# A change to a kernel

A Trainium2 kernel in Tile. Each change is traced through the code before it is run; then its result is given, and at the end why.

## The inputs

From the reference program:

~~~python
D_MODEL = 1024
BATCH = 1
SEQ = 1024
DEPTH = 1
DEC_BATCH = 8
DEC_SEQ = 1
PAST_LEN = 8192
PAGE_SIZE = 128
LRU_WIDTH = D_MODEL
LRU_BLOCKS = 16
LRU_BLOCK = LRU_WIDTH // LRU_BLOCKS
CONV_W = 4
LRU_C = 8.0
N_HEADS = 16
N_KV = 4
HEAD_DIM = D_MODEL // N_HEADS
GROUP = N_HEADS // N_KV
WINDOW = 128
Q_W = N_HEADS * HEAD_DIM
KV_W = N_KV * HEAD_DIM
N_MEM = 256
N_XHEADS = 4
XHEAD_DIM = D_MODEL // N_XHEADS
XW = N_XHEADS * XHEAD_DIM
N_BRANCH = 3
D_FF = -(-8 * D_MODEL // (3 * 256)) * 256
LN_EPS = 1e-5
ALPHA = (2 * DEPTH) ** 0.25
BETA = (8 * DEPTH) ** -0.25
COL_WIDTHS = (LRU_WIDTH, LRU_WIDTH, Q_W, KV_W, KV_W, XW, N_BRANCH * D_MODEL)
SPLIT_IDX = [int(c) for c in np.cumsum(COL_WIDTHS)[:-1]]
IN_COLS = int(sum(COL_WIDTHS))
kernel_name = "hybrid_rglru_swa_memxattn_decode_step"
_drawn_inputs = setup_inputs
def setup_inputs(seed: int = 0) -> dict:
    key = jax.random.key(seed)
    ks = iter(jax.random.split(key, 40))
    nrm = lambda shape, s=1.0: jax.random.normal(next(ks), shape, jnp.float32) * s
    L = DEPTH
    a_init = jax.random.uniform(next(ks), (L, LRU_WIDTH), jnp.float32, 0.9, 0.999)
    return {
        "x_prompt": nrm((BATCH, SEQ, D_MODEL)),
        "x_sample": nrm((DEC_BATCH, DEC_SEQ, D_MODEL)),
        "state_conv": nrm((L, DEC_BATCH, CONV_W - 1, LRU_WIDTH)),
        "state_h": nrm((L, DEC_BATCH, LRU_WIDTH)),
        "cache_win_k": nrm((L, DEC_BATCH, WINDOW, N_KV, HEAD_DIM)),
        "cache_win_v": nrm((L, DEC_BATCH, WINDOW, N_KV, HEAD_DIM)),
        "cache_mem_k": nrm((L, DEC_BATCH, N_MEM, N_XHEADS, XHEAD_DIM)),
        "cache_mem_v": nrm((L, DEC_BATCH, N_MEM, N_XHEADS, XHEAD_DIM)),
        "mem_prompt": nrm((BATCH, N_MEM, D_MODEL)),
        "w_mem_kv": nrm((L, D_MODEL, 2 * XW), D_MODEL ** -0.5),
        "w_in": nrm((L, D_MODEL, IN_COLS), D_MODEL ** -0.5),
        "b_gates": nrm((L, N_BRANCH, D_MODEL), 0.02),
        "conv_w": nrm((L, CONV_W, LRU_WIDTH), CONV_W ** -0.5),
        "conv_b": nrm((L, LRU_WIDTH), 0.02),
        "lru_wa": nrm((L, LRU_BLOCKS, LRU_BLOCK, LRU_BLOCK), LRU_BLOCK ** -0.5),
        "lru_ba": nrm((L, LRU_WIDTH), 0.02),
        "lru_wx": nrm((L, LRU_BLOCKS, LRU_BLOCK, LRU_BLOCK), LRU_BLOCK ** -0.5),
        "lru_bx": nrm((L, LRU_WIDTH), 0.02),
        "lru_lambda": jnp.log(a_init) - jnp.log1p(-a_init),
        "sinks": nrm((L, N_HEADS), 0.5),
        "w_branch": nrm((L, N_BRANCH, D_MODEL, D_MODEL), D_MODEL ** -0.5),
        "w_out": nrm((L, D_MODEL, D_MODEL), BETA * D_MODEL ** -0.5),
        "ln1_g": 1.0 + nrm((L, D_MODEL), 0.02),
        "ln1_b": nrm((L, D_MODEL), 0.02),
        "w_gate_up": nrm((L, D_MODEL, 2 * D_FF), D_MODEL ** -0.5),
        "w_down": nrm((L, D_FF, D_MODEL), BETA * D_FF ** -0.5),
        "ln2_g": 1.0 + nrm((L, D_MODEL), 0.02),
        "ln2_b": nrm((L, D_MODEL), 0.02),
    }
def setup_inputs(seed=0):
    import zlib
    import numpy as np
    out = dict(_drawn_inputs(seed))
    spreads = {}
    factors = {'b_gates': 37.608,
     'lru_ba': 8.0,
     'lru_bx': 7.369,
     'sinks': 30.685,
     'ln1_g': 2.716,
     'ln1_b': 2.797,
     'ln2_g': 7.88,
     'ln2_b': 8.752}
    for name, (base, spread) in spreads.items():
        noise = np.random.default_rng([zlib.crc32(name.encode()), seed]).standard_normal(out[name].shape)
        drawn = base * np.exp(spread * noise) if base else spread * noise
        out[name] = __import__('jax').numpy.asarray(drawn.astype(out[name].dtype))
    for name, factor in factors.items():
        out[name] = (out[name] * factor).astype(out[name].dtype)
    return out
~~~

## The kernel

This version passes the check below. Parts that the changes do not touch are left out, as marked.

~~~python
import math
from collections import deque
from contextlib import ExitStack
from functools import partial
from itertools import chain
import concourse.bass as bass
import concourse.tile as tile
from concourse import mybir
F32 = mybir.dt.float32
F32R = mybir.dt.float32r
AF = mybir.ActivationFunctionType
ALU = mybir.AluOpType
AX = mybir.AxisListType
PSUM = bass.MemoryType.PSUM
DRAM = bass.MemoryType.DRAM
P = 128
D = 1024
KT = D // P
TP = 1024
NB = 8
T = TP + NB
CH = ((0, 384), (384, 384), (768, 264))
# ... lines 23 to 32 stand in the diff
QS = 272
UNITS = (
    ("xq", 0), ("lru", 0), ("gate", 0), ("xq", 1), ("lru", 1), ("gate", 1), ("xq", 2), ("lru", 2), ("gate", 2),
    ("xq", 3), ("lru", 3), ("gate", 3), ("k", 0), ("lru", 4), ("v", 0), ("q", 0), ("lru", 5), ("gate", 4),
# ... lines 37 to 42 stand in the diff
NEG = -1.0e30
GELU_C = math.sqrt(2.0 / math.pi)
GELU_A = math.sqrt(0.044715)
V_BG, V_CW, V_CB, V_BA, V_BX, V_LAM = 0, 24, 56, 64, 72, 80
V_G1, V_B1, V_G2, V_B2, V_SNK, V_SNKD, V_EPS, V_N = 88, 96, 104, 112, 120, 136, 137, 138
class Builder:
    def __init__(self, ctx, tc, io):
        self.nc = tc.nc
        self.tc = tc
        self.io = io
        self.ctx = ctx
    def slot(self, kind, c, name, which, n=None):
        tag = f"{kind}{c}"
        return self.slots[which].tile([P, n or CH[c][1]], F32R, tag=tag, name=name, bufs=8)
    def bank(self, tag, name):
        return self.psum.tile([P, 512], F32, tag=tag, name=name, bufs=BANKS[tag])
    def split(self, hi, lo, src):
        ins = self.nc.scalar.copy(hi, src).ins
        self.nc.vector.tensor_sub(lo, src, hi.bitcast(F32))
        return ins
    def split_scaled(self, hi, lo, src, scale):
        nc = self.nc
        nc.scalar.mul(hi, src, scale)
        nc.vector.scalar_tensor_tensor(lo, src, scale, hi.bitcast(F32), op0=ALU.mult, op1=ALU.subtract)
    def half_raw(self, src, n, name):
        r = self.wpool.tile([P, D // 2], F32, tag="raw", name=name, bufs=6)
        self.last_load = self.nc.sync.dma_start(r[:, :n], src).ins
        return r
# ... lines 71 to 73 left out
    def weights(self, src, n, name):
        out = []
        for e, o in enumerate(range(0, n, D // 2)):
            nh = min(D // 2, n - o)
            raw = self.half_raw(src[:, o:o + nh], nh, f"{name}r{e}_")
            hi, lo = self.half_pair(f"{name}{e}_")
            self.last_split = self.split(hi[:, :nh], lo[:, :nh], raw[:, :nh])
            out += [(hi[:, i:i + P], lo[:, i:i + P]) for i in range(0, nh, P)]
        return out
    def mm3(self, ps, terms, closes=True):
        nc = self.nc
        last = len(terms) - 1
        for i, ((sh, sl), (mh, ml)) in enumerate(terms):
            nc.tensor.matmul(ps, sh, mh, start=i == 0, stop=False)
            nc.tensor.matmul(ps, sh, ml, start=False, stop=False)
            self.last_mm = nc.tensor.matmul(ps, sl, mh, start=False, stop=closes and i == last).ins
    def mm_tile(self, w, act, c, name, tag="mm", nk=KT):
        n = CH[c][1]
        ps = self.bank(tag, name)
        self.mm3(ps[:, :n], [(w[k], act[k][c]) for k in range(nk)])
        return ps[:, :n]
    def load_branch(self, br, c):
        act = self.act.setdefault(br, [[None] * 3 for _ in range(KT)])
        t0, n = CH[c]
        for k in range(KT):
            hi, lo = (self.slot(e, c, f"b{br}{e}{k}_{c}", br == "s") for e in "HL")
            self.nc.sync.dma_start(lo.bitcast(F32), self.scr[br][:, k, t0:t0 + n])
            self.split(hi, lo, lo.bitcast(F32))
            act[k][c] = (hi, lo)
    def setup(self):
        nc, ctx, tc, io = self.nc, self.ctx, self.tc, self.io
        self.cst = ctx.enter_context(tc.tile_pool(name="cst", bufs=1))
        self.psum = ctx.enter_context(tc.tile_pool(name="psum", bufs=1, space=PSUM))
        self.dram = ctx.enter_context(tc.tile_pool(name="scr", bufs=1, space=DRAM))
        self.ident = self.cst.tile([P, P], F32, name="ident")
        self.ones = self.cst.tile([P, P], F32R, name="ones")
# ... lines 110 to 116 stand in the diff
        nc.sync.dma_start(self.ident, io["cst"][:, 0:P])
    def zt(self, name):
        return self.z.tile([P, T], F32, tag="z", name=name, bufs=9)
    def x_quarter(self, kh, th, p):
        t = self.zt(f"x{kh}{th}{p}")
        self.x_loaded = self.nc.sync.dma_start(t, self.io["xQ"][kh, 2 * th + p]).ins
        return t
    def combos(self, load, quarter):
        nc = self.nc
        ts = [[None] * 7, [None] * 7]
        for i in reversed(range(7)):
            for p in range(2):
                ts[p][i] = tuple(self.tp.tile([P, 4, QS], F32R, tag="t", name=f"t{e}{i}_{p}", bufs=28) for e in "hl")
        raw, t = [{}, {}], [{}, {}]
        def keep(i, p, src, sign=1.0):
            hi, lo = (a[:, :, :QN] for a in ts[p][i])
            src = src.rearrange("p (k n) -> p k n", k=4)
            if sign < 0:
                self.split_scaled(hi, lo, src, sign)
            else:
                self.split(hi, lo, src)
        def fetch(*where):
            for p in range(2):
                for kh, th in where:
                    raw[p][kh, th] = self.x_quarter(kh, th, p)
# ... lines 142 to 171 left out
    def fast_load(self, u, src0, src1):
        h = D // 2
        st = {"raw": [[None, None], [None, None]], "u": u}
        def load(*halves):
            for j, e in halves:
                src = (src0, src1)[j]
                st["raw"][j][e] = self.half_raw(src[:, e * h:(e + 1) * h], h, f"ur{u}_{j}{e}")
        st["load"] = load
        return st
    def fast_quarter(self, st, i):
        nc, ((a11, a12), (a21, a22)), u = self.nc, st["raw"], st["u"]
        if i in (1, 2, 4, 5):
            src = self.w1.tile([P, D // 2], F32, tag="sum", name=f"us{u}_{i}", bufs=3)
            a, b = {1: (a21, a22), 2: (st.get(1), a11), 4: (a11, a21), 5: (st.get(2), a12)}[i]
            nc.vector.tensor_add(src, a, b)
            st[i] = src
        else:
            src = {0: a11, 3: a12, 6: a22}[i]
        hi, lo = self.half_pair(f"u{u}_{i}")
        self.split(hi, lo, src)
        st["q", i] = hi, lo
    def fast_product(self, st, i, p, ts, ps, opens):
        nc = self.nc
        sh, sl = st["q", i]
        th, tl = ts[p][i]
        mm = partial(nc.tensor.matmul, ps, skip_group_check=not opens)
        for k in range(4):
            w, xh, xl = slice(k * P, (k + 1) * P), th[:, k, :QN], tl[:, k, :QN]
# ... lines 200 to 202 left out
    def fast_step(self, st, i, ts, finish):
        nc, u = self.nc, st["u"]
        cols = lambda th, p: slice(HT * th + QN * p, HT * th + QN * (p + 1))
        small = lambda tag, p: self.w1.tile([P, QN], F32, tag=tag, name=f"{tag}{u}_{p}", bufs=2)
# ... lines 207 to 224 left out
                nc.vector.tensor_add(st["za"][:, cols(0, p)], c, st["s", 0, p])
            elif i == 4:
                nc.vector.scalar_tensor_tensor(st["zb"][:, cols(1, p)], b, -1.0, st["s", 1, p], op0=ALU.mult,
                                               op1=ALU.subtract)
            elif i == 5:
                nc.vector.tensor_add(st["za"][:, cols(1, p)], d, st["s", 2, p])
# ... lines 231 to 240 left out
        nc, io, tc = self.nc, self.io, self.tc
# ... lines 242 to 246 left out
        self.side, self.pumped = (deque(), deque()), 0
        n = len(UNITS)
        finish = [Finish(self, kind, j) for kind, j in UNITS]
        st = {}
        def load(u):
            a, b = finish[u].rows
            st[u] = self.fast_load(u, io["win"][a], io["win"][b])
            if u:
                st[u]["load"]((0, 0), (0, 1), (1, 0), (1, 1))
# ... lines 256 to 262 left out
        todo = [(u, i) for u in range(n) for i in range(7)]
        ahead = 3
# ... lines 265 to 280 left out
        hi = self.zt(f"hi_{name}{m}")
        zp, hp = z[:, :TP], hi[:, :TP]
        nc.scalar.mul(hp.bitcast(F32R), zp, scale)
        nc.vector.scalar_tensor_tensor(zp.bitcast(F32R), zp, scale, hp, op0=ALU.mult, op1=ALU.subtract)
# ... lines 285 to 287 left out
        nc, io = self.nc, self.io
# ... lines 289 to 308 left out
        nc, io = self.nc, self.io
# ... lines 310 to 317 left out
        nc, io = self.nc, self.io
# ... lines 319 to 341 left out
        for tt, ps in enumerate(pv):
# ... lines 343 to 407 left out
        last = None
# ... lines 409 to 422 left out
    def win_load(self, kv):
        nc, ph = self.nc, self.ph
        rows = lambda i: slice((i % 2) * 64, (i % 2) * 64 + 64)
# ... lines 426 to 431 left out
            st = ph.tile([P, TP], F32R, tag="st", name=f"st{kv}_{g}", bufs=6)
# ... lines 433 to 438 left out
    def win_scores(self, kv, ops, b):
        nc = self.nc
        nk = 2 if b else 1
        n = nk * P
        k0 = max(b - 1, 0) * P
        msk = self.mask[:, 256 - n:]
        ks, q, _ = ops
        snk = self.nsnk[:, 4 * kv:4 * kv + 4]
        st = self.sm.tile([P, 12], F32, tag="bst", name=f"bst{kv}_{b}", bufs=4)
        p = self.ph.tile([P, 4, 257], F32, tag="p", name=f"bp{kv}_{b}", bufs=3)
        pg = [p[:, g, :n] for g in range(4)]
# ... lines 450 to 472 left out
    def win_values(self, kv, ops, b, pg):
        nc = self.nc
        nk, vs = len(range(max(b - 1, 0), b + 1)), ops[2]
# ... lines 476 to 486 left out
        for i in range(2):
            ob = self.ph.tile([64, 256], F32, tag="ob", name=f"bob{kv}_{b}_{i}", bufs=4)
            o = ov[:, i * 256:(i + 1) * 256]
            nc.scalar.copy(ob, o[64:128, :])
            nc.vector.tensor_add(ob, o[0:64, :], ob)
            dst = self.scr["s"][:, 2 * kv + i, b * P:(b + 1) * P].rearrange("(e d) t -> d e t", e=2)
            nc.sync.dma_start(dst, ob.rearrange("p (e t) -> p e t", e=2))
    def windows(self, fill):
        self.mask = self.ph.tile([P, 256], F32, tag="mask", name="mask", bufs=1)
        self.nc.sync.dma_start(self.mask, self.io["cst"][:, P:P + 256])
        nxt, last = self.win_load(0), None
        fill(2)
        for kv in range(4):
            ops = nxt
            for b in range(8):
                pg = self.win_scores(kv, ops, b)
                if last:
                    fill(1)
                    self.win_values(*last)
                last = kv, ops, b, pg
                if b == 4 and kv < 3:
                    nxt = self.win_load(kv + 1)
        fill(1)
        self.win_values(*last)
    def product(self, step, br, m, c, wb, gate):
        nc = self.nc
# ... lines 513 to 528 stand in the diff
        ops = {}
        for m, c in order:
            if m == 0 and (c or br != "s"):
                self.load_branch(br, c)
            if c == 0:
                gate = self.gp.tile([P, T], F32, tag="gate", name=f"gt{br}{m}", bufs=2)
                nc.sync.dma_start(gate, self.scr["g"][:, 8 * n_ + m, :])
                ops[m] = self.weights(self.io["wbr"][8 * n_ + m], D, f"wb{br}{m}"), gate
            self.product(step, br, m, c, *ops[m])
            yield
    def lru_consts(self):
        nc = self.nc
        lam = self.vec[:, V_LAM:V_LAM + KT]
# ... lines 542 to 544 left out
        e, z, z2, acc, t = (w[:, 24 + 8 * i:32 + 8 * i] for i in range(5))
        self.nsnk = self.cst.tile([P, 16], F32, name="nsnk")
        nc.vector.tensor_scalar_mul(self.nsnk, self.vec[:, V_SNK:V_SNK + 16], -1.0)
        self.hbg = self.cst.tile([P, 24], F32, name="hbg")
        nc.vector.tensor_scalar_mul(self.hbg, self.vec[:, V_BG:V_BG + 24], 0.5)
        nc.vector.tensor_scalar_mul(self.hba, self.vec[:, V_BA:V_BA + 8], 0.5)
        nc.vector.tensor_scalar_mul(self.hbx, self.vec[:, V_BX:V_BX + 8], 0.5)
        nc.vector.scalar_tensor_tensor(t, lam, -1.0, lam, op0=ALU.mult, op1=ALU.max)
        nc.scalar.activation(e, t, AF.Exp, scale=-1.0)
# ... lines 554 to 563 left out
        nc.vector.scalar_tensor_tensor(t, acc, 2.0, t, op0=ALU.mult, op1=ALU.add)
# ... lines 565 to 567 left out
    def lru_setup(self):
        self.scv = self.cst.tile([P, KT, 3, NB], F32, name="scv")
        self.scvo = self.cst.tile([P, KT, 3, NB], F32, name="scvo")
        self.sh = self.cst.tile([P, KT, NB], F32, name="sh")
# ... lines 572 to 578 left out
        nc, io = self.nc, self.io
# ... lines 580 to 583 left out
    def lru(self, m, xr, yr):
        nc, io, vec = self.nc, self.io, self.vec
# ... lines 586 to 591 left out
        nc.scalar.activation(xc, xr, AF.Identity, bias=col(V_CB), scale=cw[3])
# ... lines 593 to 601 left out
        wgh, wgl = (self.z.tile([P, 256], F32R, tag=f"wg{e}", name=f"wg{e}{m}", bufs=1) for e in "hl")
        self.split(wgh, wgl, wr)
        a, ti = self.zt(f"tr{m}"), self.zt(f"ti{m}")
        for c, (t0, n) in enumerate(THIRDS):
            xch, xcl = (self.z.tile([P, n], F32R, tag=f"xc{e}", name=f"xc{e}{m}_{c}", bufs=1) for e in "hl")
# ... lines 607 to 615 left out
        th = self.zt(f"th{m}")
        nc.scalar.activation(th, a, AF.Tanh, bias=sp2, scale=sp2)
        yield
        nc.scalar.activation(a, a, AF.Exp, bias=sp4n, scale=sp4n)
        yield
        sq = self.zt(f"sq{m}")
        nc.scalar.activation(sq, th, AF.Sqrt)
        stt(th, a, 1.0, th, op0=ALU.add, op1=ALU.mult)
        yield
        stt(sq, a, 1.0, sq, op0=ALU.add, op1=ALU.mult)
        nc.gpsimd.tensor_scalar(a, th, -1.0, 1.0, op0=ALU.mult, op1=ALU.add)
        yield
        stt(ti, ti, 0.5, sq, op0=ALU.mult, op1=ALU.mult)
# ... lines 629 to 636 left out
        nc.scalar.activation(g, yr, AF.Square, scale=GELU_A)
        yield
        stt(g, g, 1.0, yr, op0=ALU.add, op1=ALU.mult)
        nc.scalar.activation(g, g, AF.Tanh, scale=GELU_C)
# ... lines 641 to 643 left out
        stt(g, sq, 0.5, g, op0=ALU.mult, op1=ALU.mult)
# ... lines 645 to 647 left out
        rows = self.sm.tile([NB, 256], F32, tag="drow", name=f"drow_{name}{m0}", bufs=1)
        ps = self.bank("o", f"drt_{name}{m0}")
# ... lines 650 to 654 left out
        nc, io, ph = self.nc, self.io, self.dp
# ... lines 656 to 671 left out
        ps = self.bank("o", f"dct{h}")
# ... lines 673 to 675 left out
        st = self.sm.tile([P, 8], F32, tag="cst", name=f"dcst{h}", bufs=4)
# ... lines 677 to 708 left out
        nc, io, dp = self.nc, self.io, self.dp
        krow = dp.tile([NB, 256], F32, tag="krow", name="krow", bufs=1)
        ps = self.bank("mm", "dkt")
# ... lines 712 to 732 left out
    def dec_win_softmax(self):
        nc, dp = self.nc, self.dp
        ps = self.bank("mm", "dst")
        nc.tensor.transpose(ps[:, :P], self.dec_sc, self.ident)
        pr = dp.tile([P, P], F32, tag="dsp", name="dsp", bufs=1)
        st = self.sm.tile([P, 8], F32, tag="cst", name="dsst", bufs=4)
        snk = self.vec[:, V_SNKD:V_SNKD + 1]
# ... lines 740 to 742 left out
        nc.scalar.activation(pr, ps[:, :P], AF.Exp, bias=st[:, 0:1], scale=1.0, accum_out=st[:, 1:2])
        nc.scalar.activation(st[:, 2:3], snk, AF.Exp, bias=st[:, 0:1], scale=1.0)
# ... lines 745 to 747 left out
        ps = self.bank("mm", "dpt")
        nc.tensor.transpose(ps[:, :P], pr, self.ident)
        nc.scalar.copy(self.dec_sc, ps[:, :P])
    def dec_win_values(self):
        nc, io, dp = self.nc, self.io, self.dp
        out = self.bank("mm", "dso")[:, :P]
        for b in range(NB):
            vv = dp.tile([P, 256], F32, tag="dk", name=f"dsv{b}", bufs=2)
            nc.sync.dma_start(vv, io["cwv"][b])
            nc.sync.dma_start(vv[0:1, :], self.vd[b:b + 1, :])
            for j in range(2):
                o = slice(b * 16 + 8 * j, b * 16 + 8 * j + 8)
                nc.tensor.matmul(out[:, o], vv[:, j * P:(j + 1) * P], self.dec_sc[:, o], start=True, stop=True)
# ... lines 761 to 812 stand in the diff
        for m in range(KT):
            nc.vector.scalar_tensor_tensor(r[m], r[m], self.vec[:, gcol + m:gcol + m + 1], rs, op0=ALU.mult,
                                           op1=ALU.mult)
            emit(m, r[m])
    def norm_step(self):
        if self.norm is not None:
            with self.tc.issue_after(self.last_mm):
                next(self.norm, None)
# ... lines 821 to 835 stand in the diff
            if m == 1:
                nc.vector.tensor_add(s1, r[0], r[1])
            elif m:
                nc.vector.tensor_add(s1, s1, r[m])
            if m:
                nc.gpsimd.tensor_add(s2, s2, sq)
        for m in range(KT):
            ps = product(m, last=m < LATE)
            if m in NORM_AT:
                self.norm_step()
# ... lines 846 to 854 stand in the diff
                with self.tc.issue_after(self.last_mm):
                    c0 = self.bank("o", "c0")[:, :n]
# ... lines 857 to 863 stand in the diff
        nc.tensor.matmul(e1, ones, s1, start=True, stop=False)
# ... lines 865 to 871 stand in the diff
        nc.scalar.activation(rs, rs, AF.Sqrt, bias=self.vec[:, V_EPS:V_EPS + 1])
        for m in range(KT):
            (nc.vector if m < 3 else nc.gpsimd).tensor_sub(r[m], r[m], mu)
        nc.vector.reciprocal(rs, rs)
        self.norm_step()
# ... lines 877 to 993 stand in the diff
                        next(jobs, None)
                with pool("ph1") as self.ph, pool("dp2") as self.dp:
# ... lines 996 to 1010 stand in the diff
        base, step = {"xq": (28, 1), "q": (16, 1), "k": (24, 1), "v": (26, 1), "gate": (36, 1), "lru": (0, 8)}[kind]
        first = base + (j if kind == "lru" else 2 * j)
        self.rows = first, first + step
    def late(self, dst, ps):
        nc, b = self.b.nc, self.b
        if self.kind == "gate":
            m = 2 * self.j + 1
            nc.scalar.activation(dst, ps, AF.Tanh, bias=b.hbg[:, m:m + 1], scale=-0.5)
        else:
            nc.scalar.mul(dst, ps, -1.0)
    def done(self, za, zb):
        nc, b, io, j = self.b.nc, self.b, self.b.io, self.j
        if self.kind == "gate":
            for z, m in ((za, 2 * j), (zb[:, HT:], 2 * j + 1)):
                nc.scalar.activation(z, z, AF.Tanh, bias=b.hbg[:, m:m + 1], scale=0.5)
            for e, z in enumerate((za, zb)):
                nc.sync.dma_start(b.scr["g"][:, 2 * j + e, :], z)
        elif self.kind == "lru":
            b.side[0].append(b.lru(j, za, zb))
        elif self.kind == "v":
            b.side[0].append(b.v_rows((za, zb)))
        else:
            scale = {"xq": 1.0 / 16.0, "q": 0.125, "k": 1.0}[self.kind]
            sign = -1.0 if self.kind == "q" else 1.0
# ... lines 1035 to 1054 left out
def _pack(i):
# ... lines 1056 to 1062 left out
    def cols(v):
# ... lines 1064 to 1074 left out
    o["wbr"] = np.concatenate([mtiles(f["w_branch"][0, n]) for n in range(3)], axis=0)
    o["wout"] = mtiles(f["w_out"][0])
    o["wgu"] = mtiles(f["w_gate_up"][0])
    o["wdn"] = mtiles(f["w_down"][0])
# ... lines 1079 to 1113 left out
    return tuple(np.ascontiguousarray(a) for a in outs)
def _program():
    import concourse.bacc as bacc
    nc = bacc.Bacc("TRN2", target_bir_lowering=False, num_devices=1, dynamic_dma_scratch_size=1024)
    io = {n: nc.dram_tensor(n, s, F32, kind="ExternalInput").ap() for n, s in _INS.items()}
    io.update({n: nc.dram_tensor(n, s, F32, kind="ExternalOutput").ap() for n, s in _OUTS.items()})
# ... lines 1120 to 1128 left out
~~~

## The check

Each version is built for the chip and then run in the instruction-level simulator with its race detector on. The run must end, and the outputs must be finite and agree with the reference within bounds. A version can fail by a data race, a semaphore race, a deadlock, NaN or inf, wrong values, a read of memory that it has not written, or a refusal by the build. The simulator fills memory that was never written with NaN and refuses most reads of bytes that still belong to an earlier tile. Tile gives a tile its slot at its first write; tiles of one tag take their slots in the order in which the code first writes them, while other ready work may be reordered; a deadlock over slots is found when the kernel is built. The race detector takes semaphore waits and drains, with what follows from them, as order. Queue order serves between TensorE's matmuls and transposes, except in the row-tile case below; on another engine it does not order a compute instruction's write after an earlier compute instruction's read, whatever the distance. It also counts as data races, when nothing orders them, two engines on one PSUM bank and 32-partition quadrant, reads included; two matmuls from different row tiles of one tiling mode into one bank and quadrant; and two Pool instructions in which different Q7 cores both read or both write the same 16 partitions, the cores being counted from each operand's start partition. A wait on an engine's compute instruction covers its earlier compute instructions. Most reads of SBUF or PSUM bytes last written under another tensor's name are refused, padding included.

## Change 1, to the kernel above

~~~diff
--- before.py
+++ after.py
@@ -23,10 +23,9 @@
 NM = 256
 NF = 22
 DEC_AT = (1, 2, 4)
-FPARTS = ((0, 8), (8, 7), (15, 7))
+FIRST = 6
 NORM_AT = (0, 3)
 LATE = 4
-LAST_CH = ((0, 0, 384), (1, 0, 384), (2, 0, 264))
 BANKS = {"mm": 3, "s": 2, "t": 2, "o": 1}
 HT = T // 2
 QN = T // 4
@@ -37,6 +36,8 @@
     ("q", 1), ("lru", 6), ("gate", 5), ("q", 2), ("lru", 7), ("gate", 6), ("q", 3), ("gate", 7), ("gate", 8),
     ("gate", 9), ("gate", 10), ("gate", 11),
 )
+GROUPS = 2
+ENTRIES = ((0, (0,)), (1, (0,)), (0, (1,)), (1, (1,))) + tuple((f, (0, 1)) for f in range(2, NF))
 THIRDS = ((0, 344), (344, 344), (688, 344))
 ALPHA = 2.0 ** 0.25
 LN_EPS = 1e-5
@@ -110,7 +111,7 @@
         self.vec = self.cst.tile([P, V_N], F32, name="vec")
         nc.vector.memset(self.ones.bitcast(F32), 1.0 / D)
         self.shift = self.cst.tile([P, P], F32R, name="shift")
-        nc.vector.memset(self.shift.bitcast(F32), -2.0 / 256)
+        nc.vector.memset(self.shift.bitcast(F32), -1.0 / 256)
     def load_consts(self):
         nc, io = self.nc, self.io
         nc.sync.dma_start(self.vec, io["vec"])
@@ -513,16 +514,17 @@
         t0, n = CH[c]
         ps = self.mm_tile(wb, self.act[br], c, f"br{br}{m}_{c}")
         t = gate[:, t0:t0 + n]
-        dst = self.M[m][:, t0:t0 + n]
-        if step == 0:
-            nc.vector.scalar_tensor_tensor(dst, t, 1.0, ps, op0=ALU.add, op1=ALU.mult)
-            return
-        nc.vector.scalar_tensor_tensor(t, t, 1.0, ps, op0=ALU.add, op1=ALU.mult)
-        nc.vector.tensor_add(dst, dst, t)
-        if step == 2:
-            hi, lo = (self.slot(e, c, f"m{e}{m}_{c}", 0) for e in "HL")
-            self.split(hi, lo, dst)
-            self.merged[m][c] = (hi, lo)
+        if step:
+            nc.vector.scalar_tensor_tensor(t, t, 1.0, ps, op0=ALU.add, op1=ALU.mult)
+        for g in range(GROUPS):
+            a, b = max(t0, g * HT), min(t0 + n, (g + 1) * HT)
+            if a >= b:
+                continue
+            dst = self.H[g][:, m, a - g * HT:b - g * HT]
+            if step:
+                nc.vector.tensor_add(dst, dst, gate[:, a:b])
+            else:
+                nc.vector.scalar_tensor_tensor(dst, gate[:, a:b], 1.0, ps[:, a - t0:b - t0], op0=ALU.add, op1=ALU.mult)
     def branch(self, step, br):
         nc, n_ = self.nc, "asc".index(br)
         order = [(m, c) for c in range(3) for m in range(2)] + [(m, c) for m in range(2, KT) for c in range(3)]
@@ -761,52 +763,108 @@
         res = dp.tile([P, KT, NB], F32, tag="dout", name="dout", bufs=1)
         self.dec_heads(res, out.rearrange("p (b j e g) -> p b j e g", b=NB, j=2, e=2), False)
         nc.sync.dma_start(self.scr["s"][:, :, TP:T], res)
-    def resident(self, src, nk, name, which):
-        nc = self.nc
-        raws = [self.half_raw(src[:, o:min(o + 512, nk * P)], min(512, nk * P - o), f"{name}r{o}")
-                for o in range(0, nk * P, 512)]
+    def wide(self, name):
+        return self.arena.tile([P, HT], F32R, tag="u", name=name, bufs=56)
+    def temp(self, name):
+        return self.late.tile([P, HT], F32, tag="w", name=name, bufs=7)
+    def fetched(self, name):
+        return self.late.tile([P, HT], F32, tag="x", name=name, bufs=2)
+    def load_rows(self, src, name):
+        hi, lo = self.wide(f"{name}h"), self.wide(f"{name}l")
+        self.nc.sync.dma_start(lo.bitcast(F32), src)
+        self.split(hi, lo, lo.bitcast(F32))
+        return hi, lo
+    def streamed(self, src, nk, acts, pss):
+        nc = self.nc
+        for k0 in range(0, nk, 4):
+            n = min(4, nk - k0)
+            w = self.weights(src[:, k0 * P:(k0 + n) * P], n * P, f"sw{self.seq()}_")
+            for c, ps in enumerate(pss):
+                for j, (sh, sl) in enumerate(w):
+                    k = k0 + j
+                    mh, ml = acts[k][c]
+                    nc.tensor.matmul(ps, sh, mh, start=k == 0, stop=False)
+                    nc.tensor.matmul(ps, sh, ml, start=False, stop=False)
+                    self.last_mm = nc.tensor.matmul(ps, sl, mh, start=False, stop=self.closes and k == nk - 1).ins
+    def seq(self):
+        self.count += 1
+        return self.count
+    def pieces(self, pair):
+        return [tuple(a[:, c * QN:(c + 1) * QN] for a in pair) for c in range(2)]
+    def branch_group(self, g):
+        nc, io = self.nc, self.io
+        cols = slice(g * HT, (g + 1) * HT)
+        acts = [self.pieces(self.load_rows(self.scr["s"][:, k, cols], f"bs{g}_{k}")) for k in range(KT)]
+        merged = []
+        for m in range(KT):
+            gate = self.fetched(f"gts{g}_{m}")
+            nc.sync.dma_start(gate, self.scr["g"][:, 8 + m, cols])
+            pss = [self.bank("mm", f"brs{g}_{m}_{c}")[:, :QN] for c in range(2)]
+            self.streamed(io["wbr"][8 + m], KT, acts, pss)
+            if m in NORM_AT:
+                self.norm_step()
+            for c, ps in enumerate(pss):
+                t = gate[:, c * QN:(c + 1) * QN]
+                nc.vector.scalar_tensor_tensor(t, t, 1.0, ps, op0=ALU.add, op1=ALU.mult)
+            dst = self.H[g][:, m, :]
+            (nc.gpsimd if m < 6 else nc.vector).tensor_add(dst, dst, gate)
+            hi, lo = self.wide(f"mh{g}_{m}"), self.wide(f"ml{g}_{m}")
+            self.split(hi, lo, dst)
+            merged.append(self.pieces((hi, lo)))
+        return merged
+    def out_group(self, g, merged, between):
+        nc, io = self.nc, self.io
+        cols = slice(g * HT, (g + 1) * HT)
+        rs = [self.H[g][:, m, :] for m in range(KT)]
+        s1 = self.temp(f"o1s{g}")
+        for m in range(KT):
+            xr = self.fetched(f"xres{g}_{m}")
+            nc.sync.dma_start(xr, io["xT"][:, m, cols])
+            nc.scalar.mul(xr, xr, ALPHA)
+            pss = [self.bank("mm", f"op{g}_{m}_{c}")[:, :QN] for c in range(2)]
+            self.streamed(io["wout"][m], KT, merged, pss)
+            for c, ps in enumerate(pss):
+                o = slice(c * QN, (c + 1) * QN)
+                nc.vector.scalar_tensor_tensor(rs[m][:, o], ps, 0.5, xr[:, o], op0=ALU.mult, op1=ALU.add)
+            self.add_up(s1, rs, m, nc.gpsimd if m < 6 else nc.vector)
+            between(m)
+        def emit(m, v):
+            nc.scalar.activation(v, v, AF.Identity, bias=self.vec[:, V_B1 + m:V_B1 + m + 1])
+        self.norm_start(self.layer_norm(rs, s1, V_G1, emit, f"n1{g}"))
+    def add_up(self, s1, rs, m, eng):
+        if m == 1:
+            eng.tensor_add(s1, rs[0], rs[1])
+        elif m > 1:
+            eng.tensor_add(s1, s1, rs[m])
+    def col_mean(self, s, n, name):
+        nc = self.nc
+        hi, lo = (self.late.tile([P, HT], F32R, tag=f"l{e}", name=f"{name}{e}", bufs=1)[:, :n] for e in "hl")
+        self.split(hi, lo, s)
         out = []
-        for c in range(3):
-            k0, k1 = 3 * c, min(3 * c + 3, nk)
-            n = (k1 - k0) * P
-            hi, lo = (self.slot(e, c, f"{name}{e}{c}", which, n) for e in "HL")
-            for e, raw in enumerate(raws):
-                a, b = max(k0, 4 * e), min(k1, 4 * e + 4)
-                if a < b:
-                    o = slice((a - k0) * P, (b - k0) * P)
-                    self.split(hi[:, o], lo[:, o], raw[:, (a - 4 * e) * P:(b - 4 * e) * P])
-            out += [(hi[:, i * P:(i + 1) * P], lo[:, i * P:(i + 1) * P]) for i in range(k1 - k0)]
+        for c in range(0, n, QN):
+            ps = self.bank("ot"[c // QN], f"{name}p{c}")[:, :QN]
+            nc.tensor.matmul(ps, self.ones, hi[:, c:c + QN], start=True, stop=False)
+            nc.tensor.matmul(ps, self.ones, lo[:, c:c + QN], start=False, stop=True)
+            out.append((slice(c, c + QN), ps))
         return out
-    def mm_res(self, w, act, c, name, tag="mm"):
-        n = CH[c][1]
-        ps = self.bank(tag, name)
-        self.mm3(ps[:, :n], [(w[k], act[k][c]) for k in range(len(w))])
-        return ps[:, :n]
-    def col_mean(self, s, n, name):
-        nc = self.nc
-        hi = self.ph.tile([P, 384], F32R, tag="lh", name=f"{name}h", bufs=1)[:, :n]
-        lo = self.ph.tile([P, 384], F32R, tag="ll", name=f"{name}l", bufs=1)[:, :n]
-        self.split(hi, lo, s)
-        ps = self.bank("o", f"{name}p")[:, :n]
-        nc.tensor.matmul(ps, self.ones, hi, start=True, stop=False)
-        nc.tensor.matmul(ps, self.ones, lo, start=False, stop=True)
-        return ps
-    def layer_norm(self, c, r, s1, gcol, emit, name, late=False):
-        nc, ph = self.nc, self.ph
+    def layer_norm(self, r, s1, gcol, emit, name, late=False):
+        nc = self.nc
         n = r[0].shape[1]
         yield
-        mu = self.col_mean(s1, n, f"{name}mu{c}")
-        s2 = ph.tile([P, 384], F32, tag="s2", name=f"{name}s2{c}", bufs=1)[:, :n]
+        mu = self.temp(f"{name}mu")[:, :n]
+        for o, ps in self.col_mean(s1, n, f"{name}m"):
+            nc.scalar.copy(mu[:, o], ps)
+        s2 = self.temp(f"{name}s2")[:, :n]
         for m in range(KT):
             nc.vector.tensor_sub(r[m], r[m], mu)
-            sq = s2 if m == 0 else ph.tile([P, 384], F32, tag="sq", name=f"{name}sq{c}_{m}", bufs=2)[:, :n]
+            sq = s2 if m == 0 else self.temp(f"{name}sq{m}")[:, :n]
             nc.scalar.activation(sq, r[m], AF.Square)
             if m:
                 nc.vector.tensor_add(s2, s2, sq)
         yield
-        var = self.col_mean(s2, n, f"{name}va{c}")
-        rs = ph.tile([P, 384], F32, tag="rs", name=f"{name}rs{c}", bufs=1)[:, :n]
-        nc.scalar.activation(rs, var, AF.Sqrt, bias=self.vec[:, V_EPS:V_EPS + 1])
+        rs = self.temp(f"{name}rs")[:, :n]
+        for o, ps in self.col_mean(s2, n, f"{name}v"):
+            nc.scalar.activation(rs[:, o], ps, AF.Sqrt, bias=self.vec[:, V_EPS:V_EPS + 1])
         if late:
             yield
         nc.vector.reciprocal(rs, rs)
@@ -821,15 +879,183 @@
     def norm_start(self, norm):
         self.norm = norm
         next(norm)
+    def h_combos(self, p):
+        nc = self.nc
+        out = self.ht[p] = [[] for _ in range(7)]
+        x = lambda kh, th, j: self.H[p][:, 4 * kh + 2 * j:4 * kh + 2 * j + 2, th * QN:(th + 1) * QN]
+        t3 = lambda t: t.rearrange("p (k n) -> p k n", k=2)
+        def keep(i, src, sign=1.0):
+            hi, lo = (self.wide(f"h{e}{p}_{i}_{len(out[i])}") for e in "hl")
+            (self.split if sign > 0 else partial(self.split_scaled, scale=sign))(t3(hi), t3(lo), src)
+            out[i].append((hi, lo))
+        def combine(op, name, a, b, eng):
+            t = t3(self.temp(f"{name}{p}"))
+            eng.tensor_tensor(t, a, b, op)
+            return t
+        t2 = [None] * 2
+        d = [None] * 2
+        for j in range(2):
+            keep(0, x(0, 0, j))
+        for j in range(2):
+            keep(1, combine(ALU.subtract, f"t1{j}", x(0, 0, j), x(0, 1, j), nc.gpsimd))
+            yield
+        for j in range(2):
+            d[j] = combine(ALU.subtract, f"t3{j}", x(1, 1, j), x(0, 1, j), nc.vector)
+            t2[j] = combine(ALU.add, f"t2{j}", d[j], x(0, 0, j), nc.vector)
+            keep(2, t2[j], -1.0)
+            yield
+        for j in range(2):
+            keep(3, x(1, 0, j))
+        yield
+        for j in range(2):
+            keep(4, d[j])
+        yield
+        for j in range(2):
+            keep(5, x(1, 1, j))
+        yield
+        for j in range(2):
+            keep(6, combine(ALU.subtract, f"t4{j}", t2[j], x(1, 0, j), nc.gpsimd))
+    def ffn_step(self, st, i, ps_of, names):
+        nc, f = self.nc, st["u"]
+        small = lambda tag, p: self.late.tile([P, QN], F32, tag=tag, name=f"{tag}{names}_{p}", bufs=2)
+        lo_, hi_ = slice(0, QN), slice(QN, HT)
+        for p in ps_of:
+            if i == 0:
+                st["b", p] = self.bank("mm", f"fb{names}_{p}")[:, :QN]
+            elif i == 1:
+                st["d", p] = self.bank("t", f"fd{names}_{p}")[:, :QN]
+            elif i == 3:
+                st["c", p] = self.bank("s", f"fc{names}_{p}")[:, :QN]
+                st["za", p] = self.temp(f"fza{names}_{p}")
+            b, c, d = st.get(("b", p)), st.get(("c", p)), st.get(("d", p))
+            ps = {0: b, 1: d, 2: b, 3: c, 4: b, 5: d, 6: b}[i]
+            opens = i in (0, 1, 3)
+            sh, sl = st["q", i]
+            mm = partial(nc.tensor.matmul, ps, skip_group_check=not opens)
+            for k in range(4):
+                w, o = slice(k * P, (k + 1) * P), slice((k % 2) * QN, (k % 2 + 1) * QN)
+                xh, xl = (a[:, o] for a in self.ht[p][i][k // 2])
+                mm(sh[:, w], xh, start=opens and k == 0, stop=False)
+                mm(sh[:, w], xl, start=False, stop=False)
+                self.last_mm = mm(sl[:, w], xh, start=False, stop=k == 3).ins
+            za = st.get(("za", p))
+            if i in (0, 1, 2):
+                st["s", i, p] = small(("p1s", "p5s", "u2s")[i], p)
+                if i == 1:
+                    nc.scalar.mul(st["s", i, p], ps, 0.5)
+                else:
+                    nc.scalar.copy(st["s", i, p], ps)
+            elif i == 3:
+                nc.vector.tensor_add(za[:, lo_], c, st["s", 0, p])
+            elif i == 4:
+                st["zb", p] = small("zb", p)
+                nc.vector.scalar_tensor_tensor(st["zb", p], b, -0.5, st["s", 1, p], op0=ALU.mult, op1=ALU.subtract)
+            elif i == 5:
+                nc.vector.tensor_add(za[:, hi_], d, st["s", 2, p])
+                t = st["t", p] = self.temp(f"ft{names}_{p}")
+                nc.scalar.activation(t, za, AF.Tanh, scale=0.5)
+                nc.vector.scalar_tensor_tensor(t, t, 1.0, za, op0=ALU.add, op1=ALU.mult)
+                nc.vector.tensor_mul(t[:, hi_], t[:, hi_], st["zb", p])
+            else:
+                t = st["t", p]
+                nc.vector.scalar_tensor_tensor(t[:, lo_], b, -0.5, t[:, lo_], op0=ALU.mult, op1=ALU.mult)
+                nc.sync.dma_start(self.scr["f"][:, f, p * HT:(p + 1) * HT], t)
+    def gate_up(self):
+        io = self.io
+        n = len(ENTRIES)
+        st = {}
+        def load(e):
+            f = ENTRIES[e][0]
+            st[e] = self.fast_load(f, io["wgu"][f], io["wgu"][NF + f])
+            st[e]["load"]((0, 0), (0, 1), (1, 0), (1, 1))
+        load(0)
+        todo = [(e, i) for e in range(n) for i in range(7)]
+        ahead = 3
+        for v, j in todo[:ahead]:
+            self.fast_quarter(st[v], j)
+        rows = [[None] * 2 for _ in range(NF)]
+        wanted = deque((k, g) for g in range(2) for k in range(FIRST))
+        for k, (e, i) in enumerate(todo):
+            if i == 1 and e + 1 < n:
+                load(e + 1)
+            if k + ahead < len(todo):
+                v, j = todo[k + ahead]
+                self.fast_quarter(st[v], j)
+            self.ffn_step(st[e], i, ENTRIES[e][1], str(e))
+            if e == 0 and i in NORM_AT:
+                self.norm_step()
+            if (e, i) == (0, 4):
+                for _ in self.h_combos(1):
+                    pass
+            if e == n - 1 and i < 6:
+                for _ in range(2):
+                    r, g = wanted.popleft()
+                    rows[r][g] = self.down_rows(r, g)
+            if i == 6:
+                del st[e]
+        return rows
+    def down_rows(self, f, g):
+        return self.pieces(self.load_rows(self.scr["f"][:, f, g * HT:(g + 1) * HT], f"fg{f}_{g}"))
+    def down(self, rows):
+        nc, io = self.nc, self.io
+        self.norm = None
+        def accumulate(m, f0, f1, quarters, first, tag):
+            pss = [self.bank(tag[c % len(tag)], f"d{f0}_{m}_{q}")[:, :QN] for c, q in enumerate(quarters)]
+            acts = [[rows[f][q // 2][q % 2] for q in quarters] for f in range(f0, f1)]
+            self.streamed(io["wdn"][m][:, f0 * P:f1 * P], f1 - f0, acts, pss)
+            for q, ps in zip(quarters, pss):
+                a = self.H[q // 2][:, m, (q % 2) * QN:(q % 2 + 1) * QN]
+                if first:
+                    nc.vector.scalar_tensor_tensor(a, a, ALPHA, ps, op0=ALU.mult, op1=ALU.add)
+                else:
+                    nc.vector.tensor_add(a, a, ps)
+        pending = deque((f, g) for g in range(2) for f in range(FIRST, NF))
+        def fetch(n):
+            for _ in range(n):
+                if pending:
+                    f, g = pending.popleft()
+                    rows[f][g] = self.down_rows(f, g)
+        for m in range(KT):
+            fetch(2)
+            accumulate(m, 0, FIRST, (0, 1, 2, 3), True, ("mm", "s"))
+        s1 = self.temp("o2s0")
+        rs = [self.H[0][:, m, :] for m in range(KT)]
+        def emitter(t0, n):
+            def emit(m, v, scale=1.0):
+                nc.scalar.activation(v, v, AF.Identity, bias=self.vec[:, V_B2 + m:V_B2 + m + 1], scale=scale)
+                nc.sync.dma_start(io["o_y"][:, m, t0:t0 + n], v)
+            return emit
+        for m in range(KT):
+            fetch(2)
+            accumulate(m, FIRST, NF, (0, 1), False, ("mm", "s"))
+            self.add_up(s1, rs, m, nc.gpsimd if m < 6 else nc.vector)
+        fetch(len(pending))
+        self.norm_start(self.layer_norm(rs, s1, V_G2, emitter(0, HT), "n20"))
+        rs = [self.H[1][:, m, :QN] for m in range(KT)]
+        s1 = self.temp("o2s1")[:, :QN]
+        for m in range(KT):
+            accumulate(m, FIRST, NF, (2,), False, (("mm", "s")[m % 2],))
+            if m in NORM_AT:
+                self.norm_step()
+            self.add_up(s1, rs, m, nc.vector)
+        self.norm_start(self.layer_norm(rs, s1, V_G2, emitter(HT, QN), "n21", True))
+        rs = [self.H[1][:, m, QN:] for m in range(KT)]
+        def product(m, last=True):
+            ps = self.bank(("mm", "s")[m % 2], f"dl{m}")[:, :QN]
+            self.closes = last
+            self.streamed(io["wdn"][m][:, FIRST * P:], NF - FIRST, [[rows[f][1][1]] for f in range(FIRST, NF)], [ps])
+            self.closes = True
+            return ps
+        self.last_layer_norm(QN, rs, product, V_G2, emitter(HT + QN, QN))
     def last_layer_norm(self, n, r, product, gcol, emit):
-        nc, ph = self.nc, self.ph
+        nc = self.nc
         ones = self.ones.bitcast(F32)
-        tile_ = lambda tag, name, bufs, dt=F32: ph.tile([P, 384], dt, tag=tag, name=name, bufs=bufs)[:, :n]
-        s1, s2 = tile_("s1", "ls1", 1), tile_("s2", "ls2", 1)
-        hi, lo = (ph.tile([P, n], F32R, tag=f"c0{e}", name=f"c0{e}", bufs=1) for e in "hl")
+        tile_ = lambda name: self.temp(name)[:, :n]
+        s1, s2 = tile_("ls1"), tile_("ls2")
+        hi, lo = (self.late.tile([P, n], F32R, tag=f"c0{e}", name=f"c0{e}", bufs=1) for e in "hl")
         e1, e2 = self.bank("t", "le1")[:, :n], self.bank("t", "le2")[:, :n]
         def account(m):
-            sq = s2 if m == 0 else tile_("sq", f"lsq{m}", 2)
+            sq = s2 if m == 0 else tile_(f"lsq{m}")
             nc.scalar.activation(sq, r[m], AF.Square)
             if m == 7:
                 return sq
@@ -846,9 +1072,9 @@
             if m >= LATE:
                 nc.tensor.matmul(ps, self.shift, hi, start=False, stop=False)
                 nc.tensor.matmul(ps, self.shift, lo, start=False, stop=True)
-            nc.vector.scalar_tensor_tensor(r[m], ps, 0.5, r[m], op0=ALU.mult, op1=ALU.add)
+            nc.vector.tensor_add(r[m], ps, r[m])
             if m == 1:
-                s = tile_("xres", "lc0", 3)
+                s = tile_("lc0")
                 nc.vector.tensor_add(s, r[0], r[1])
                 self.split(hi, lo, s)
             elif m == LATE - 1:
@@ -857,7 +1083,7 @@
                     nc.tensor.matmul(c0, self.shift, hi, start=True, stop=False)
                     nc.tensor.matmul(c0, self.shift, lo, start=False, stop=True)
                 for k in range(LATE):
-                    nc.vector.scalar_tensor_tensor(r[k], c0, 0.5, r[k], op0=ALU.mult, op1=ALU.add)
+                    nc.vector.tensor_add(r[k], c0, r[k])
                     account(k)
             elif m >= LATE:
                 sq = account(m)
@@ -865,7 +1091,7 @@
         nc.tensor.matmul(e2, ones, s2, start=True, stop=False)
         nc.tensor.matmul(e1, ones, r[7], start=False, stop=True)
         nc.tensor.matmul(e2, ones, sq, start=False, stop=True)
-        mu, rs = tile_("xres", "lmu", 3), tile_("gt", "lrs", 3)
+        mu, rs = tile_("lmu"), tile_("lrs")
         nc.scalar.activation(rs, e1, AF.Square)
         nc.scalar.copy(mu, e1)
         nc.vector.tensor_sub(rs, e2, rs)
@@ -877,117 +1103,26 @@
         for m in range(KT):
             nc.vector.tensor_mul(r[m], r[m], rs)
             emit(m, r[m], self.vec[:, gcol + m:gcol + m + 1])
-    def out_proj(self, merged):
-        nc, io, ph = self.nc, self.io, self.ph
-        self.accs = [self.acc.tile([P, T], F32, tag="acc", name=f"acc{m}", bufs=8) for m in range(KT)]
-        h = [[None] * 3 for _ in range(KT)]
-        self.norm = None
-        w = [None] * KT
-        for c, (t0, n) in enumerate(CH):
-            s1 = ph.tile([P, 384], F32, tag="s1", name=f"o1s{c}", bufs=1)[:, :n]
-            rs = []
-            for m in range(KT):
-                if c == 0:
-                    w[m] = self.resident(io["wout"][m], KT, f"wo{m}", 1)
-                ps = self.mm_res(w[m], merged, c, f"op{m}_{c}", tag=("mm", "s")[m % 2])
-                if m in NORM_AT:
-                    self.norm_step()
-                xr = ph.tile([P, 384], F32, tag="xres", name=f"xres{m}_{c}", bufs=3)[:, :n]
-                nc.sync.dma_start(xr, io["xT"][:, m, t0:t0 + n])
-                nc.scalar.mul(xr, xr, ALPHA)
-                r = self.accs[m][:, t0:t0 + n]
-                nc.vector.scalar_tensor_tensor(r, ps, 0.5, xr, op0=ALU.mult, op1=ALU.add)
-                if m == 1:
-                    nc.vector.tensor_add(s1, rs[0], r)
-                elif m > 1:
-                    nc.vector.tensor_add(s1, s1, r)
-                rs.append(r)
-            def emit(m, v, c=c):
-                bias = self.vec[:, V_B1 + m:V_B1 + m + 1]
-                hi, lo = (self.slot(e, c, f"h{e}{m}_{c}", 0) for e in "HL")
-                nc.scalar.activation(hi, v, AF.Identity, bias=bias)
-                nc.vector.scalar_tensor_tensor(lo, v, bias, hi.bitcast(F32), op0=ALU.add, op1=ALU.subtract)
-                nc.gpsimd.tensor_scalar(v, v, bias, ALPHA, op0=ALU.add, op1=ALU.mult)
-                h[m][c] = (hi, lo)
-            self.norm_start(self.layer_norm(c, rs, s1, V_G1, emit, "n1"))
-        return h
-    def ffn(self, h):
-        nc, io, ph = self.nc, self.io, self.ph
-        def gate_up(f, c, wg, wu, j):
-            t0, n = CH[c]
-            pg = self.mm_tile(wg, h, c, f"fg{f}_{c}", tag=("s", "t")[c % 2])
-            self.norm_step()
-            t = ph.tile([P, 384], F32, tag="gt", name=f"ft{f}_{c}", bufs=3)[:, :n]
-            nc.scalar.activation(t, pg, AF.Tanh, scale=0.5)
-            nc.vector.scalar_tensor_tensor(t, t, 1.0, pg, op0=ALU.add, op1=ALU.mult)
-            pu = self.mm_tile(wu, h, c, f"fu{f}_{c}")
-            nc.vector.tensor_mul(t, t, pu)
-            hi, lo = (self.slot(e, c, f"g{e}{f}_{c}", 1) for e in "HL")
-            self.split(hi, lo, t)
-            g[j][c] = (hi, lo)
-        for p, (f0, nf) in enumerate(FPARTS):
-            g = [[None] * 3 for _ in range(nf)]
-            todo = []
-            for j in range(nf):
-                f = f0 + j
-                wg = self.weights(io["wgu"][f], D, f"wfg{f}")
-                wu = self.weights(io["wgu"][NF + f], D, f"wfu{f}")
-                for c in range(3):
-                    gate_up(f, c, wg, wu, j)
-            if p < 2:
-                for m in range(KT):
-                    w = self.weights(io["wdn"][m][:, f0 * P:(f0 + nf) * P], nf * P, f"wd{p}_{m}")
-                    for c, (t0, n) in enumerate(CH):
-                        ps = self.mm_tile(w, g, c, f"d{p}_{m}_{c}", nk=nf)
-                        a = self.accs[m][:, t0:t0 + n]
-                        nc.vector.scalar_tensor_tensor(a, ps, 0.5, a, op0=ALU.mult, op1=ALU.add)
-        w, self.norm = [None] * KT, None
-        for i, (c, off, n) in enumerate(LAST_CH):
-            t0 = CH[c][0] + off
-            rs = [self.accs[m][:, t0:t0 + n] for m in range(KT)]
-            gi = [(hi[:, off:off + n], lo[:, off:off + n]) for hi, lo in (g[k][c] for k in range(nf))]
-            def product(m, last=True, i=i, n=n, gi=gi):
-                ps = self.bank(("mm", "s")[m % 2], f"dl{m}_{i}")[:, :n]
-                self.mm3(ps, [(w[m][k], gi[k]) for k in range(nf)], last)
-                return ps
-            def emit(m, v, scale=1.0, t0=t0, n=n):
-                nc.scalar.activation(v, v, AF.Identity, bias=self.vec[:, V_B2 + m:V_B2 + m + 1], scale=scale)
-                nc.sync.dma_start(io["o_y"][:, m, t0:t0 + n], v)
-            if i == len(LAST_CH) - 1:
-                self.last_layer_norm(n, rs, product, V_G2, emit)
-                break
-            s1 = ph.tile([P, 384], F32, tag="s1", name=f"o2s{i}", bufs=1)[:, :n]
-            for m, r in enumerate(rs):
-                if i == 0:
-                    w[m] = self.resident(io["wdn"][m][:, f0 * P:(f0 + nf) * P], nf, f"wdl{m}", 0)
-                ps = product(m)
-                if m in NORM_AT:
-                    self.norm_step()
-                nc.vector.scalar_tensor_tensor(r, ps, 0.5, r, op0=ALU.mult, op1=ALU.add)
-                if m == 1:
-                    nc.vector.tensor_add(s1, rs[0], r)
-                elif m > 1:
-                    nc.vector.tensor_add(s1, s1, r)
-            self.norm_start(self.layer_norm(i, rs, s1, V_G2, emit, "n2", i == len(LAST_CH) - 2))
     def build(self):
         nc, tc, io = self.nc, self.tc, self.io
         self.setup()
-        self.sm = self.ctx.enter_context(tc.tile_pool(name="sm", bufs=4))
         shapes = {"c": [P, KT, T], "s": [P, KT, T], "a": [P, KT, T], "g": [P, 24, T], "xq": [P, KT, 2, TP],
-                  "q": [P, KT, 2, TP], "k": [P, 2, 2, TP], "v": [P, 8, 512]}
+                  "q": [P, KT, 2, TP], "k": [P, 2, 2, TP], "v": [P, 8, 512], "f": [P, NF, T]}
         self.scr = {b: self.dram.tile(n, F32, name=f"scr_{b}") for b, n in shapes.items()}
         self.cdec = self.cst.tile([P, KT, NB], F32, name="cdec")
         pool = lambda name, side="left": tc.tile_pool(name=name, bufs=1, side=side, reuse_waits="tile")
         self.wpool = self.ctx.enter_context(pool("wpool"))
         self.ctx.enter_context(pool("edge", "right")).tile([P, 8], F32, name="edge")
+        early = ExitStack()
+        self.sm = early.enter_context(tc.tile_pool(name="sm", bufs=4, side="right", reuse_waits="tile"))
         with pool("tp", "right") as self.tp, pool("w1") as self.w1, pool("z") as self.z, pool("dp1") as self.dp:
             self.project()
-        self.act, self.merged = {}, [[None] * 3 for _ in range(KT)]
-        with pool("acc") as self.acc, pool("slots0", "right") as slots0:
-            self.slots = [slots0]
-            self.M = [self.acc.tile([P, T], F32, tag="acc", name=f"M{m}", bufs=8) for m in range(KT)]
-            with ExitStack() as gp:
-                self.gp = gp.enter_context(pool("gp"))
+        self.act = {}
+        self.count, self.closes, self.norm = 0, True, None
+        with pool("acc") as acc:
+            self.H = [acc.tile([P, KT, HT], F32, name=f"H{g}") for g in range(GROUPS)]
+            with pool("slots0", "right") as slots0, pool("gp") as self.gp:
+                self.slots = [slots0]
                 jobs = chain(self.branch(0, "a"), self.branch(1, "c"))
                 def fill(n):
                     for _ in range(n):
@@ -996,15 +1131,20 @@
                     self.mem_attention(fill)
                 with pool("ph2") as self.ph:
                     self.windows(fill)
-                with ExitStack() as late:
-                    self.slots.append(late.enter_context(pool("slots1", "right")))
-                    self.load_branch("s", 0)
-                    fill(4)
-                    for _ in self.branch(2, "s"):
-                        pass
-                    gp.close()
-                    with pool("ph5") as self.ph:
-                        self.ffn(self.out_proj(self.merged))
+                for _ in jobs:
+                    pass
+            early.close()
+            with pool("late") as self.late, pool("arena", "right") as self.arena:
+                self.w1 = self.late
+                self.ht = [None, None]
+                merged = self.branch_group(0)
+                self.out_group(0, merged, lambda m: None)
+                merged = self.branch_group(1)
+                combos = self.h_combos(0)
+                self.out_group(1, merged, lambda m: next(combos, None))
+                for _ in combos:
+                    pass
+                self.down(self.gate_up())
 class Finish:
     def __init__(self, b, kind, j):
         self.b, self.kind, self.j = b, kind, j
~~~

### Trace

1. Hunks in order.
 - Constants: `FPARTS` and `LAST_CH` go; `FIRST = 6`, `GROUPS`, `ENTRIES` (24 entries) arrive.
 - `shift`: -2/256 becomes -1/256.
 - `product`: writes `self.H[g]` split at column 516 instead of `M`; step 2 is gone from it.
 - `resident`, `mm_res`: replaced by `wide` (tag "u", 56 slots), `temp` ("w", 7), `fetched` ("x", 2), `streamed`, `branch_group`, `out_group`.
 - `col_mean`, `layer_norm`: half-sequence width, banks "o" and "t".
 - `h_combos`, `ffn_step`, `gate_up`, `down`: seven-product FFN, with results through DRAM `scr["f"]`.
 - `last_layer_norm`: the 0.5 factors go; temps come from "w".
 - `build`: `sm` moves to the right side and is closed early; pools `late`, `arena`.

2. Space, padded to 32 bytes. HT = 516 gives 2064, padded 2080; QN = 258 gives 1032, padded 1056. "u" 56×2080 = 116480. w, x, lh and ll: 11×2080 = 22880. Four small tags ×2×1056 = 8448. c0h, c0l 2112. "sum" 3×2048 = 6144. H 2×16512 = 33024. Sum 189088. The former last phase: acc 33024, two slot pools 132096, ph5 13×1536+2112 = 22080, sum 187200. Growth is 1888, but `sm` is now closed first, and its printed tags alone (drow 1024, bst 256, cst 128) return 1408. Net growth is at most 480 bytes, less with unseen `sm` tags. The full total needs the left-out pair tags of `wpool`, so it cannot be formed; the growth is small.

3. Pool nesting. On the right: edge, sm, then tp (closed), slots0 (closed), then `early.close()`, then arena. Last opened, first closed. On the left acc sits on wpool, with gp and ph closed before late. Later code uses `self.late`, `self.arena`, and `self.w1 = self.late`; no changed line after the close reads `self.sm` or `self.ph`.

4. `product`, chunk 1 (384..768). g=0: a=384, b=516, `H[0][:, m, 384:516]` from `ps[:, 0:132]`. g=1: a=516, b=768, `H[1][:, m, 0:252]` from `ps[:, 132:384]`. Chunk 2: g=1, 252..516. Chunk 0: g=0 only. Every H column is written at step 0 before step 1 adds to it. Branch "s" takes gate rows `8 + m`, and `"asc".index("s")` is 1, which agrees.

5. Are the seven products right? Weight sums: σ1=a21+a22, σ2=σ1+a11, a11+a21, σ2+a12, with a11, a12, a22 plain. Activations: x11; x11-x12; -(x22-x12+x11); x21; x22-x12; x22; t2-x21. In Winograd's form with row 2 negated: C11 = b0 + c. C12 = P1+P6 (`u2s`) + d, d holding P5+P3. -C22 = b after i=4, plus P5. -C21 = b after i=6. Code: `zb = -0.5*b - 0.5*d` is 0.5·C22; the i=6 line multiplies by -0.5·b, which is 0.5·C21. `t` is (tanh(g/2)+1)·g, twice silu, so 0.5 makes silu·u, and the removed 0.5 in the down projection is accounted for. Signs hold.

6. Residual scale. The old emit multiplied by ALPHA; now emit leaves h and `accumulate(..., True, ...)` does a·ALPHA + ps once, for quarters 0–3. `h_combos` needs unscaled h and runs before that. The shift product formerly took 0.5·(-2/256); now it is -1/256 with a plain add. Same number.

7. Norm timing. `norm_start` runs to the first yield. Group 0: steps at m=0 and m=3 of `branch_group(1)`; the second runs to the end, so H[0] is final before `h_combos(0)`. Group 1: steps at (0,0) and (0,3) of `gate_up`; `h_combos(1)` comes at (0,4). Entries 0 and 1 use p=0 only, and entry 2 is the first with p=1. So `self.ht[1]` exists by then.

8. Slots of "u". Could 56 deadlock? acts0 16, merged0 16, acts1 16, then merged1 takes freed acts0 slots. Combos 0 need 28 beside merged1's 16: 44. Combos 1 need 28: 12 free plus the 16 of merged1, whose last matmul lies in `out_group(1)`; exactly 56. In the last entry each step i<6 frees 4+4 tiles, and the two `down_rows` take 4. Six trips load 12 rows, 24 tiles, matching `wanted`.

9. In `down`, the first loop fetches 16 rows of g=0 (32 tiles): 24+32 = 56 once the last combos are read. The second loop: rows 1–12 of g=1 take the 24 released slots; at m=6 and m=7 four rows remain, needing g=0 rows that are read until `accumulate(7, FIRST, NF, (0, 1), ...)`. Does that block the weights of m=6, 7, which use the same sync queue? Those loads use tag "raw", so no slot edge joins them to "u", and ready work may be moved ahead of a tile without a slot. The first reader of those rows is the later `(2,)` loop. No cycle is forced.

10. Slots of "w", 7. `out_group(1)`: s1, d0, t20, d1, t21 stay live, t1 tiles are freed, t4 pair makes 7. At (0,4): za, d0, t20, d1, t21, with the t4 pair at most 7, and d is freed by `keep(4, ...)` before t4. s1's reader `split` in `col_mean` waits for no "w" tile. Steady FFN: za and ft for two p, 4. End: n21's rs, ls1, ls2, lsq7, lmu, lrs: 6. It fits.

11. PSUM. FFN steady: mm holds b for two p of 3, t holds two d, s two c. Norm 1 needs "o" and one "t" while entry 0 holds one d, so 2 suffice. `accumulate` with four quarters takes two mm and two s. End: e1, e2 fill "t"; n20 has finished with its "t" bank at m=3 of the `(2,)` loop, and n21 is QN wide, so "o" only. c0 takes "o" after n21's variance bank has been read.

12. Legality and order. Pool instructions touch only SBUF: H, gate, s1, temps, all from partition 0, so each core keeps its own sixteen partitions. The Trainium skill's PSUM page bars Pool from PSUM; every ps reader here is vector or scalar. Matmul outputs are 258 columns, under one bank. Reads of b and d between products (i=0, 1, 2, 4) are reads of a partial sum, each after a product whose last matmul has `stop` set (`stop=k == 3`); that same page allows such reads in hardware when synchronised; the accesses are on tiles, so the semaphores are generated.

13. DRAM: `scr["f"]` columns p·HT for row f are written at i=6 in full (`t` covers both halves) before `down_rows(f, g)` in trace order; rows below 6 come from entries 0–7, and row 21 is fetched only in `down`. All are accesses of one DRAM tile.

14. Weighing. No access lacks a writer, no count overflows, no factor is lost. The riskiest new access is the refilling of "u" for g=1 rows, closed by `accumulate(m, FIRST, NF, (0, 1), False, ("mm", "s"))`, whose last trip frees them without needing them. Residual doubt lies in the space total and the exact 56. The forecast is a pass.

Verdict before the run: it passes the check (chance of passing: 77 in 100).

### Result

The version passed the check. It also gave the right result on a Trainium2 chip.

## Why change 1 passed

A near version deadlocked:

~~~text
DeadlockException: Deadlock detected!
Tile n21vh_25290 (needed by I-25292, InstTensorCopy from kernel.py::61) is waiting for a slot of tag 'lh' of pool 'late' (bufs=1); all of that tag's slots are held by c0h_24946.
If the tiles on a line above must be live at the same time, raise bufs= for their tag or give some of them another tag.
  line 1262, in kernel: nc = _program()
  line 1256, in _program: with tile.TileContext(nc) as tc, ExitStack() as ctx:
~~~

From that version to this one (the hunks that bear on the fault; 6 others are left out):

~~~diff
--- before.py
+++ after.py
@@ -1051,5 +1053,5 @@
         tile_ = lambda name: self.temp(name)[:, :n]
         s1, s2 = tile_("ls1"), tile_("ls2")
-        hi, lo = (self.late.tile([P, n], F32R, tag=f"l{e}", name=f"c0{e}", bufs=1) for e in "hl")
+        hi, lo = (self.late.tile([P, n], F32R, tag=f"c0{e}", name=f"c0{e}", bufs=1) for e in "hl")
         e1, e2 = self.bank("t", "le1")[:, :n], self.bank("t", "le2")[:, :n]
         def account(m):
~~~

The place most easily broken is where the unfinished norm `n21` interleaves with `last_layer_norm`. At m == 1 `self.split(hi, lo, s)` writes `c0h`. At m == 3 `self.norm_step()` resumes `n21`, and `col_mean` first writes its variance tile, `n21vh`, in tag `lh` with `bufs=1`. `c0h` is still live: the `c0` matmuls follow, and the `self.shift` matmuls read it for every `m >= LATE`, up to m = 7.

This version uses `tag=f"c0{e}"`, so `c0h` and `lh` have separate slots. The near version had `tag=f"l{e}"`. Its message says that `n21vh_25290`, needed by I-25292, waits for `lh`, all of whose slots are held by `c0h_24946`.

The message does not print the rest of the cycle. Likely: tag "o" has one bank and its tiles are first written in code order, so `c0` cannot start before `n21`'s variance bank, which needs `n21vh`. `c0h` is in turn not released before the `c0` matmuls read it.

The deciding rule, one slot per `bufs=1` tag given at first write in code order, comes from the message and Tile's slot order. The kernel before the change also gave `c0` tags of their own. The near version produced no program; this one also gave the right result on the chip.

The trace in hindsight. The forecast was right, but the deciding interleaving was not examined. Step 2 counts `c0h, c0l` only as bytes. Step 11 sees "c0 takes "o" after n21's variance bank has been read", half of the likely cycle, without asking about `lh`.

Step 10's "t4 pair makes 7" for `out_group(1)` is too high in code order: there `keep(4, d[j])` reads `d0` and `d1` for the last time before any `t4` is written, so in code order `s1`, `t20`, `t21` and two `t4` tiles make 5; ready work may be reordered, so more can be live together.

Step 2's total rests on left-out lines; step 9 rests on ready loads being reordered. The result settles both doubts for the build: space suffices, and 56 "u" slots and 7 "w" slots do not deadlock.

To carry over. When a suspended generator is resumed inside another routine, check each `bufs=1` tag they share: a tile whose remaining reads in the outer routine wait for the resumed part must not hold the slot that part needs, as can happen where both also queue for one PSUM bank.
